# A change to a kernel

A Trainium2 kernel in raw Bass. Each change is traced through the code before it is run; then its result is given, and at the end why.

## The inputs

From the reference program:

~~~python
D_MODEL = 1024
BATCH = 1
SEQ = 512
DEPTH = 2
N_MIXERS = 2
EPS = 1e-6
Q_BLOCK = 128
NEG_INF = -1e30
MEM_LEN = 256
XATTN_HEADS = 4
XATTN_WIDTH = D_MODEL // 4
XATTN_HEAD_DIM = XATTN_WIDTH // XATTN_HEADS
TOKEN_MIX_WIDTH = D_MODEL - XATTN_WIDTH
QK_NOPE_DIM = 64
QK_ROPE_DIM = 32
QK_HEAD_DIM = QK_NOPE_DIM + QK_ROPE_DIM
V_HEAD_DIM = 64
MLA_HEADS = TOKEN_MIX_WIDTH // V_HEAD_DIM
Q_LORA_RANK = D_MODEL // 4
KV_LORA_RANK = D_MODEL // 8
MLA_IN = Q_LORA_RANK + KV_LORA_RANK + QK_ROPE_DIM
ROPE_THETA = 10000.0
POOL_WINDOWS = (2, 4, 8, 16)
POOL_GROUPS = len(POOL_WINDOWS)
POOL_GROUP_WIDTH = TOKEN_MIX_WIDTH // POOL_GROUPS
N_EXPERT_GROUPS = 4
EXPERTS_PER_GROUP = 8
N_EXPERTS = N_EXPERT_GROUPS * EXPERTS_PER_GROUP
TOP_K = 2
D_EXPERT = D_MODEL // 4
kernel_name = 'hybrid_mla_pool_memxattn_hmoe'
_drawn_inputs = setup_inputs
def setup_inputs(seed: int = 0) -> dict:
    key = jax.random.key(seed)
    ks = iter(jax.random.split(key, 32))
    f32 = jnp.float32
    n_mla = (DEPTH + 1) // 2
    n_pool = DEPTH // 2
    def w(shape, fan_in):
        return jax.random.normal(next(ks), shape, f32) * (fan_in ** -0.5)
    def gain(shape, s=0.05):
        return 1.0 + s * jax.random.normal(next(ks), shape, f32)
    x = jax.random.normal(next(ks), (BATCH, SEQ, D_MODEL), f32)
    mem = jax.random.normal(next(ks), (BATCH, MEM_LEN, D_MODEL), f32)
    offset = jax.random.randint(next(ks), (BATCH, 1), 0, 4096, dtype=jnp.int32)
    positions = (offset + jnp.arange(SEQ, dtype=jnp.int32)[None, :]).astype(jnp.int32)
    return {
        'x': x,
        'mem': mem,
        'positions': positions,
        'g_mix': gain((DEPTH, D_MODEL)),
        'w_in_mla': w((n_mla, D_MODEL, MLA_IN + XATTN_WIDTH), D_MODEL),
        'g_q_lat': gain((n_mla, Q_LORA_RANK)),
        'w_uq': w((n_mla, Q_LORA_RANK, MLA_HEADS * QK_HEAD_DIM), Q_LORA_RANK),
        'g_kv_lat': gain((n_mla, KV_LORA_RANK)),
        'w_ukv': w((n_mla, KV_LORA_RANK, MLA_HEADS * (QK_NOPE_DIM + V_HEAD_DIM)), KV_LORA_RANK),
        'w_in_pool': w((n_pool, D_MODEL, TOKEN_MIX_WIDTH + XATTN_WIDTH), D_MODEL),
        'w_pool_mix': w((n_pool, POOL_GROUPS, POOL_GROUP_WIDTH, POOL_GROUP_WIDTH), POOL_GROUP_WIDTH),
        'pool_scale': gain((n_pool, TOKEN_MIX_WIDTH), 0.1),
        'g_mem': gain((D_MODEL,)),
        'w_mem_kv': w((D_MODEL, 2 * XATTN_WIDTH), D_MODEL),
        'w_o': w((DEPTH, D_MODEL, D_MODEL), D_MODEL),
        'g_ffn': gain((DEPTH, D_MODEL)),
        'w_router_group': w((DEPTH, D_MODEL, N_EXPERT_GROUPS), D_MODEL),
        'b_router_group': 0.01 * jax.random.normal(next(ks), (DEPTH, N_EXPERT_GROUPS), f32),
        'w_router_expert': w((DEPTH, D_MODEL, N_EXPERTS), D_MODEL),
        'b_router_expert': 0.01 * jax.random.normal(next(ks), (DEPTH, N_EXPERTS), f32),
        'w_expert_gate': w((DEPTH, N_EXPERTS, D_MODEL, D_EXPERT), D_MODEL),
        'w_expert_up': w((DEPTH, N_EXPERTS, D_MODEL, D_EXPERT), D_MODEL),
        'w_expert_down': w((DEPTH, N_EXPERTS, D_EXPERT, D_MODEL), D_EXPERT),
        'g_final': gain((D_MODEL,)),
    }
def setup_inputs(seed=0):
    import zlib
    import numpy as np
    out = dict(_drawn_inputs(seed))
    spreads = {}
    factors = {'b_router_group': 6.074, 'g_mem': 3.908}
    for name, (base, spread) in spreads.items():
        noise = np.random.default_rng([zlib.crc32(name.encode()), seed]).standard_normal(out[name].shape)
        drawn = base * np.exp(spread * noise) if base else spread * noise
        out[name] = __import__('jax').numpy.asarray(drawn.astype(out[name].dtype))
    for name, factor in factors.items():
        out[name] = (out[name] * factor).astype(out[name].dtype)
    return out
~~~

## The kernel

This version passes the check below. Parts that the changes do not touch are left out, as marked.

~~~python
from contextlib import ExitStack
import numpy as np
import concourse.bass as bass
from concourse import mybir
F32 = mybir.dt.float32
F32R = mybir.dt.float32r
BF16 = mybir.dt.bfloat16
I32 = mybir.dt.int32
ALU = mybir.AluOpType
ACT = mybir.ActivationFunctionType
AX = mybir.AxisListType
P = 128
# ... lines 13 to 15 left out
WINDOWS = (2, 4, 8, 16)
XHEADS = 4
GROUPS = 4
PER_GROUP = 8
SLOTS = 64
RING = 4
NO_TOKEN = 1 << 20
def program(nc, x, mem, positions, g_mix, w_in_mla, g_q_lat, w_uq, g_kv_lat, w_ukv, w_in_pool, w_pool_mix,
            pool_scale, g_mem, w_mem_kv, w_o, g_ffn, w_router_group, b_router_group, w_router_expert,
            b_router_expert, w_expert_gate, w_expert_up, w_expert_down, g_final, out):
    S, D = x.shape[1:]
    M = mem.shape[1]
    NT, MT, KD = S // P, M // P, D // P
# ... lines 29 to 41 left out
    E = w_expert_gate.shape[1]
    FE = w_expert_gate.shape[3]
# ... lines 44 to 47 left out
    ROUNDS = S // SLOTS
    HALO = P + max(WINDOWS) - 1
# ... lines 50 to 53 left out
    with ExitStack() as ctx:
        place = {}
        def sb(name, shape, dt=F32):
            place[name] = nc.sbuf_base
            return ctx.enter_context(nc.sbuf_tensor(name, shape, dt))
# ... lines 59 to 61 left out
        def sem(name):
            if name not in sems:
                sems[name] = ctx.enter_context(nc.semaphore(name))
            return sems[name]
        xn_dram = [nc.dram_tensor(f"xn_rows_{l}", (S, D), F32, kind="Internal").ap() for l in range(2)]
        slot_dram = [nc.dram_tensor(f"slot_table_{l}", (S * E, 1), I32, kind="Internal").ap() for l in range(2)]
        y_dram = [nc.dram_tensor(f"expert_rows_{l}", (2 * S, D), F32, kind="Internal").ap() for l in range(2)]
        X = sb("X", [P, NT, D])
        XN = sb("XN", [P, NT, D])
        HT = sb("HT", [P, KD * S])
        WIN = sb("WIN", [P, KD * D])
        WE = sb("WE", [P, RING, 3 * KD * FE])
        T = sb("T", [P, 5376])
        MK = sb("MK", [P, XW // P, M])
        MV = sb("MV", [P, MT, XW])
        WR = sb("WR", [P, KD, NR])
        ident = sb("ident", [P, P])
        identb = sb("identb", [P, P], BF16)
        causal = sb("causal", [P, P], BF16)
# ... lines 81 to 86 stand in the diff
        slot_pos = sb("slot_pos", [P, 2 * NT], I32)
        SIDX = sb("SIDX", [P, ROUNDS * E], I32)
        INV = SIDX[:, 0:S * E // P]
        GIDX = sb("GIDX", [P, ROUNDS * E], I32)
        gidx = sb("gidx", [P, RING], I32)
        sidx = sb("sidx", [P, 2], I32)
        extra = sb("extra", [P, 1], I32)
        GN = sb("GN", [P, 3, KD])
        gq = sb("gq", [P, KQ])
# ... lines 96 to 99 left out
        def view(base, at, *shape):
            n = int(np.prod(shape))
            v = base[:, at:at + n]
            if len(shape) == 2:
                v = v.rearrange("p (a b) -> p a b", a=shape[0])
            if len(shape) == 3:
                v = v.rearrange("p (a b c) -> p a b c", a=shape[0], b=shape[1])
            return v
# ... lines 108 to 158 left out
        GU = 2 * KD * FE
        GU_HI = over("WIN", 0, "gate_up_hi", [P, 2, GU], F32R)
# ... lines 161 to 167 left out
        LS = view(T, 256, NT, GROUPS)
        EG = view(T, 272, NT, GROUPS)
        SC = view(T, 288, NT, PER_GROUP)
        OG = view(T, 320, NT, GROUPS)
        LE = view(T, 384, NT, E)
# ... lines 173 to 180 stand in the diff
        small = view(T, 1280, 64)
        CF = view(T, 1536, ROUNDS * E)
        banks = [ctx.enter_context(nc.psum_tensor(f"bank{i}", [P, 512], F32)) for i in range(8)]
        def bank(i, *shape):
            v = banks[i][:, :]
            if shape:
                v = v[:, 0:int(np.prod(shape))].rearrange("p (a b) -> p a b", a=shape[0])
            return v
        def wide(ap, *shape):
            return ap.to_broadcast(list(shape))
        def wait(eng, name, count):
            if not isinstance(count, int) or count > 0:
                eng.wait_ge(sem(name), count)
        def feat(w):
            return w.rearrange("(p k) n -> p (k n)", p=P)
        def row(v):
# ... lines 197 to 203 stand in the diff
        @block.sync
        def _(sp):
            for t in range(NT):
                sp.dma_start(X[:, t, :], x[0, t * P:(t + 1) * P, :]).then_inc(sem(f"x_in_{t}"), 16)
            for j, g in enumerate((g_mix[0], g_mem, g_mix[1])):
# ... lines 209 to 217 left out
            for l in range(2):
                sp.dma_start(slot_dram[l].rearrange("(p n) a -> p (n a)", p=P), INV).then_inc(sem("slot_cleared"), 16)
            def load_gate_up(l, u, e):
                for j, w in enumerate((w_expert_gate, w_expert_up)):
                    src = w[l, bass.ds(e, 1)].rearrange("a (p k) n -> p (a k n)", p=P)
                    sp.dma_start(WE[:, u, j * KD * FE:(j + 1) * KD * FE], src).then_inc(sem(f"gu_in_{u}"), 16)
            def load_down(l, u, e):
                src = w_expert_down[l, bass.ds(e, 1)].rearrange("a (p k) n -> p (a k n)", p=P)
                sp.dma_start(WE[:, u, GU:], src).then_inc(sem(f"down_in_{u}"), 16)
            for l in range(2):
# ... lines 228 to 239 left out
                else:
                    sp.wait_ge(sem("d_full"), 2 * len(WINDOWS))
# ... lines 242 to 247 left out
                    sp.dma_start(xn_dram[l][t * P:(t + 1) * P, :], XN[:, t, :]).then_inc(sem("xn_out"), 16)
                for u in range(2, RING):
# ... lines 250 to 259 stand in the diff
                    if not isinstance(e, int) or e >= 1:
                        sp.wait_ge(sem("y_full"), e)
# ... lines 262 to 267 left out
                sp.wait_ge(sem("y_full"), E - RING)
                load_down(l, RING - 1, E - 1)
# ... lines 270 to 275 stand in the diff
                                e = sp.snap(RING * q + u)
                                sp.wait_ge(sem("y_full"), sp.snap(E * r + RING * q + (E + u - RING + 1)))
# ... lines 278 to 280 left out
                for t in range(NT):
                    for j in range(2):
                        sp.dma_start(YL[t][:, j, :], y_dram[l][j * S + t * P:j * S + (t + 1) * P, :])\
# ... lines 284 to 298 left out
        def _(pool):
            steps = [0]
            def link(ins):
                steps[0] += 1
                ins.then_inc(sem("pool_step"), 1)
                pool.wait_ge(sem("pool_step"), steps[0])
# ... lines 305 to 313 left out
            pool.memset(INV, NO_TOKEN).then_inc(sem("inv_ready"), 1)
# ... lines 315 to 317 left out
            pool.affine_select(out=ident[:, :], in_=ident[:, :], compare_op=ALU.not_equal, fill=1.0, base=0,
                               pattern=[[-1, P]], channel_multiplier=1).then_inc(sem("constants"), 1)
# ... lines 320 to 326 left out
            link(pool.affine_select(out=identb[:, :], in_=identb[:, :], compare_op=ALU.not_equal, fill=1.0, base=0,
                                    pattern=[[-1, P]], channel_multiplier=1))
            link(pool.memset(causal[:, :], 0.0))
            link(pool.affine_select(out=causal[:, :], in_=causal[:, :], compare_op=ALU.is_ge, fill=NEG_INF, base=0,
                                    pattern=[[-1, P]], channel_multiplier=1))
            link(pool.memset(onesb[:, :], 1.0))
            link(pool.affine_select(out=before[:, :], in_=onesb[:, :], compare_op=ALU.is_gt, fill=0.0, base=0,
# ... lines 334 to 339 stand in the diff
                           allow_small_or_imprecise_dtypes=True))
            pool.iota(dest[:, :], pattern=[[S, 2], [P, NT]], base=0, channel_multiplier=1)\
# ... lines 342 to 364 left out
            def band_matrices():
                for g, w in enumerate(WINDOWS):
                    link(pool.memset(band[:, g, :], 1.0))
                    link(pool.affine_select(out=band[:, g, :], in_=band[:, g, :], compare_op=ALU.is_ge, fill=0.0,
                                            base=0, pattern=[[1, HALO]], channel_multiplier=-1))
                    link(pool.affine_select(out=band[:, g, :], in_=band[:, g, :], compare_op=ALU.is_gt, fill=0.0,
                                            base=w, pattern=[[-1, HALO]], channel_multiplier=1))
                    link(pool.iota(ramp[:, g, :], pattern=[[1, 16]], base=1, channel_multiplier=0,
                                   allow_small_or_imprecise_dtypes=True))
# ... lines 374 to 387 stand in the diff
                gather_bound = pool.to_reg(S - 1)
                scatter_bound = pool.to_reg(2 * S - 1)
                def settle():
                    pool.sem_inc(sem("pool_settled"), 1)
                def gather(u, e):
                    u %= RING
                    wait(pool, "xg_full", e - (RING - 1))
                    pool.tensor_copy(gidx[0:SLOTS, u:u + 1], GIDX[0:SLOTS, bass.ds(e, 1)])\
                        .then_inc(sem("gidx_set"), 1)
                    pool.wait_ge(sem("gidx_set"), e + 1)
                    settle()
                    pool.indirect_dma_start(
                        out=XG[0:SLOTS, u, :], out_offset=None, in_=xn_dram[l],
                        in_offset=bass.IndirectOffsetOnAxis(ap=gidx[0:SLOTS, u:u + 1], axis=0),
                        bounds_check=gather_bound, oob_is_err=False).then_inc(sem(f"xg_in{l}_{u}"), 16)
                def scatter(u, e, turn):
                    b = u % 2
                    wait(pool, f"scattered{l}_{b}", 16 * turn)
                    pool.tensor_copy(sidx[0:SLOTS, b:b + 1], SIDX[0:SLOTS, bass.ds(e, 1)])\
                        .then_inc(sem("sidx_set"), 1)
                    pool.wait_ge(sem("sidx_set"), e + 1)
# ... lines 409 to 411 left out
                    pool.indirect_dma_start(
                        out=y_dram[l], out_offset=bass.IndirectOffsetOnAxis(ap=sidx[0:SLOTS, b:b + 1], axis=0),
                        in_=YS[0:SLOTS, b, :], in_offset=None, bounds_check=scatter_bound, oob_is_err=False)\
# ... lines 415 to 420 stand in the diff
                with pool.Fori(0, E // RING - 2) as i:
# ... lines 422 to 426 left out
                pool.wait_ge(sem("extra_ready"), l + 1)
# ... lines 428 to 434 stand in the diff
                                e = pool.snap(E * r + RING * q + (E + u))
# ... lines 436 to 439 left out
                if l == 0:
                    for name in expert_counts:
# ... lines 442 to 460 left out
        def chunk(w, c):
            return w.rearrange("p (j n) -> p j n", j=2)[:, :, c * CHUNK // 2:(c + 1) * CHUNK // 2]
        @block.scalar
        def _(act):
# ... lines 465 to 512 left out
            def head_nope(s, h):
# ... lines 514 to 517 left out
                act.activation(kT[s][0:NOPE, :], bank(5)[0:NOPE, :], ACT.Copy).then_inc(sem("k_nope"), 1)
# ... lines 519 to 529 left out
            def head_pt(t, h):
                act.wait_ge(sem("p_T"), 4 * h + t + 1)
                wait(act, "o_done", 4 * h + t - 1)
# ... lines 533 to 539 left out
            for t in range(NT):
                act.wait_ge(sem("z_full"), 2 * t + 1)
                act.activation(ZS[:, t, 0:ZA], bank(2 + 2 * (t % 2))[:, 0:ZA], ACT.Copy).then_inc(sem("z_key"), 1)
# ... lines 543 to 553 left out
            for m in range(XW // P):
                act.wait_ge(sem("mk_full"), m + 1)
                act.activation(MK[:, m, :], bank(2 + m)[:, 0:M], ACT.Copy).then_inc(sem("mem_ready"), 1)
            act.wait_ge(sem("small_in"), 16 * 6)
            for k in range(KQ):
                act.wait_ge(sem("lat_T"), k + 1)
                act.activation(QLT[:, k, :], bank(k), ACT.Copy, scale=gq[:, k:k + 1]).then_inc(sem("lat_ready"), 1)
            act.wait_ge(sem("lat_T"), 3)
            act.activation(KVT, bank(2), ACT.Copy, scale=gkv[:, 0:1]).then_inc(sem("lat_ready"), 1)
            for t in range(NT):
                act.wait_ge(sem("v_full"), 2 * t + 1)
                act.activation(V[:, t, 0:MW // 2], bank(0)[:, 0:MW // 2], ACT.Copy).then_inc(sem("v_act"), 1)
# ... lines 566 to 583 left out
            head_step(0, H - 2, H - 3)
            head_step(1, H - 1, H - 2)
# ... lines 586 to 599 stand in the diff
                    wait(act, "y_full", e - 1)
                    for k in range(KF):
                        act.activation(DOWN_HI[:, b, k * D:(k + 1) * D], WE[:, u, GU + k * D:GU + (k + 1) * D],
                                       ACT.Copy).then_inc(sem("down_hi"), 1)
                def gate(u, e):
                    b = u % 2
                    act.wait_ge(sem("gu_full"), e + 1)
                    wait(act, "at_full", e - 1)
                    act.activation(SG[0:SLOTS, b, :], bank(2 + b)[0:SLOTS, 0:FE], ACT.Silu).then_inc(sem("sg_ready"), 1)
                def rows_hi(u, e):
                    b = u % 2
                    act.wait_ge(sem("xg_full"), e + 1)
                    wait(act, "gu_full", e - 1)
                    act.activation(XGT[:, b, 0, :], bank(b), ACT.Copy).then_inc(sem("x_hi"), 1)
                def hidden_hi(u, e):
                    b = u % 2
                    act.wait_ge(sem("at_full"), e + 1)
                    wait(act, "y_full", e - 1)
                    act.activation(AT[:, b, 0, :], bank(4 + b)[:, 0:KF * SLOTS], ACT.Copy).then_inc(sem("a_hi"), 1)
                def rows_out(u, e, turn):
                    b = u % 2
                    act.wait_ge(sem("y_full"), e + 1)
                    wait(act, f"scattered{l}_{b}", 16 * turn)
                    act.activation(YS[0:SLOTS, b, 0:D // 2], bank(6)[0:SLOTS, :], ACT.Copy).then_inc(sem("ys_act"), 1)
                def step(u, e, lap, turn, before, after, after_lap):
                    if after is not None:
                        split_gate_up(u + 1, after, after_lap)
                    gate(u, e)
                    if after is not None:
                        rows_hi(u + 1, after)
                    split_down(u, e, lap)
# ... lines 631 to 637 stand in the diff
                    step(e, e, 0, (e - 1) // 2, e - 1 if e else None, e + 1, (e + 1) // RING)
                with act.Fori(0, E // RING - 2) as i:
# ... lines 640 to 646 left out
                act.wait_ge(sem("extra_ready"), l + 1)
                rounds = act.value_load(extra[0:1, 0:1], min_val=0, max_val=ROUNDS - 1)
                with act.If(rounds > 0):
                    with act.Fori(0, rounds) as r:
                        with act.Fori(0, E // RING) as q:
                            for u in range(RING):
                                e = act.snap(E * r + RING * q + (E + u))
                                lap = act.snap(E // RING * r + q + E // RING)
                                split_gate_up(u, e, lap)
                                rows_hi(u, e)
                                gate(u, e)
                                split_down(u, e, lap)
# ... lines 659 to 668 stand in the diff
            experts(0)
            norm_squares(3)
            norm_turned(3)
            for t in range(NT):
                act.wait_ge(sem("zp_full"), 2 * t + 1)
                act.activation(U[:, t, 0:512], bank(2 + 2 * (t % 2)), ACT.Copy).then_inc(sem("u_act"), 1)
            act.wait_ge(sem("qcT_full1"), 1)
            act.activation(QCT1[:, 0, :], bank(0), ACT.Copy).then_inc(sem("qct_act"), 1)
            for j in range(0, 2 * len(WINDOWS), 2):
                act.wait_ge(sem("d_full"), j + 1)
                act.activation(dT[0:HW, j, :], bank(6)[0:HW, :], ACT.Copy, scale=1.0 / WINDOWS[j // 2])\
# ... lines 680 to 685 stand in the diff
            experts(1)
            norm_squares(5)
        @block.vector
        def _(dve):
            steps = [0]
            def link(ins):
                steps[0] += 1
                ins.then_inc(sem("dve_step"), 1)
                dve.wait_ge(sem("dve_step"), steps[0])
            def norm_tile(n, t):
# ... lines 696 to 701 left out
                if n in (2, 4, 5):
                    if t == 0:
                        dve.wait_ge(sem("gain_in"), 16 * ((n + 1) // 2))
                    g, done = (gfin, "fin") if n == 5 else (gain, "xn")
                    dve.scalar_tensor_tensor(out=XN[:, t, :], in0=X[:, t, :], scalar=r, in1=g, op0=ALU.mult,
                                             op1=ALU.mult).then_inc(sem(done), 1)
                else:
                    dve.tensor_scalar(XN[:, t, :], norm_source(n)[:, t, :], r, None, ALU.mult).then_inc(sem("xn"), 1)
# ... lines 710 to 721 left out
            def cross_attention(l):
# ... lines 723 to 734 left out
                for h in range(XHEADS):
# ... lines 736 to 748 left out
                    dve.tensor_tensor(XN[:, :, MW + h * XD:MW + (h + 1) * XD], bank(6 + p, NT, XD),
                                      wide(r, P, NT, XD), ALU.mult).then_inc(sem("xmix"), 1)
# ... lines 751 to 754 left out
            def residual(l):
                for t in range(NT):
                    for j in range(2):
                        dve.wait_ge(sem("o_full"), 2 * NT * l + 2 * t + j + 1)
# ... lines 759 to 764 stand in the diff
                    dve.wait_ge(sem("constants"), 4)
                    dve.wait_ge(sem("small_in"), 16 * 6)
                logits = bank(6, NT, NR)
                b = bias_r[:, l, :].rearrange("p (a n) -> p a n", a=1)
                link(dve.tensor_tensor(LG, logits, wide(b, P, NT, NR), ALU.add))
                def col(at, n=1):
                    return small[:, at:at + NT].rearrange("p (t a) -> p t a", a=1)
                def first_of(best_of, n, out_):
                    w = tie[:, 0:n].rearrange("p (a n) -> p a n", a=1)
                    link(dve.scalar_tensor_tensor(out=SC[:, :, 0:n], in0=best_of, scalar=0.0, in1=wide(w, P, NT, n),
                                                  op0=ALU.is_equal, op1=ALU.mult))
                    link(dve.tensor_reduce(small[:, 16:20], SC[:, :, 0:n], AX.X, ALU.max))
# ... lines 777 to 784 stand in the diff
                def og():
                    return OG.rearrange("p t (g a) -> p (t g) a", a=1)
                link(dve.tensor_copy(LE, LG[:, :, GROUPS:]))
                link(dve.tensor_tensor(by_group(LE), by_group(LE), wide(og(), P, NT * GROUPS, PER_GROUP), ALU.mult))
                link(dve.tensor_reduce(SEL, LE.rearrange("p t (g j) -> p t j g", g=GROUPS), AX.X, ALU.add))
                link(dve.tensor_reduce(small[:, 8:12], SEL, AX.X, ALU.max))
# ... lines 791 to 798 stand in the diff
                    for t in range(NT):
                        g = OG[:, t, :].rearrange("p (g a) -> p g a", a=1)
                        j = o[:, t, :].rearrange("p (a j) -> p a j", a=1)
                        ins = dve.tensor_tensor(a[:, t, :].rearrange("p (g j) -> p g j", g=GROUPS),
# ... lines 803 to 816 stand in the diff
                for j, a in enumerate((A1, A2)):
                    link(dve.tensor_tensor(PM, POS, a, ALU.mult))
                    with nc.allow_low_precision(reason="small whole numbers"):
# ... lines 820 to 838 stand in the diff
                        .then_inc(sem("gu_lo"), 1)
            def experts(l):
                def split_down(u, e):
                    u, b = u % RING, u % 2
                    for k in range(KF):
                        dve.wait_ge(sem("down_hi"), KF * e + k + 1)
                        at = slice(GU + k * D, GU + (k + 1) * D)
                        dve.tensor_tensor(W_LO[u][:, at], WE[:, u, at], DOWN_HI[:, b, k * D:(k + 1) * D].bitcast(F32),
                                          ALU.subtract).then_inc(sem("down_lo"), 1)
                def rows_lo(u, e):
                    b = u % 2
                    dve.wait_ge(sem("x_hi"), e + 1)
                    dve.tensor_tensor(XGT[:, b, 1, :], bank(b), XGT[:, b, 0, :].bitcast(F32), ALU.subtract)\
                        .then_inc(sem("x_lo"), 1)
# ... lines 853 to 862 left out
                def rows_out(u, e, turn):
                    b = u % 2
                    dve.wait_ge(sem("y_full"), e + 1)
                    wait(dve, f"scattered{l}_{b}", 16 * turn)
                    dve.tensor_copy(YS[0:SLOTS, b, D // 2:], bank(7)[0:SLOTS, :]).then_inc(sem("ys_dve"), 1)
# ... lines 868 to 886 left out
                rows_out(E - 1, E - 1, (E - 1) // 2)
# ... lines 888 to 893 stand in the diff
                                e = dve.snap(E * r + RING * q + (E + u))
                                split_gate_up(u, e)
# ... lines 896 to 949 left out
            for at, src, s in ((NOPE, cos, 1.0), (NOPE + HALF, cos, 1.0), (QKD, sin, -1.0), (QKD + HALF, sin, 1.0)):
                dve.tensor_scalar(tbl_tok[:, :, at:at + HALF], src, s, None, ALU.mult).then_inc(sem("tbl_ready"), 1)
# ... lines 952 to 960 left out
            dve.tensor_scalar(stat[:, 24:28], stat[:, 24:28], 1.0 / QR, EPS, ALU.mult, ALU.add).then_inc(sem("lat_var"), 1)
# ... lines 962 to 988 left out
            def head_rope(s, h):
                dve.wait_ge(sem("q_full"), h + 1)
                wait(dve, "scores_full", 3 * h)
# ... lines 992 to 997 left out
            def head_max(h):
                wait(dve, "probs", 4 * h)
# ... lines 1000 to 1004 left out
            def head_pt(t, h):
                dve.wait_ge(sem("p_T"), 4 * h + t + 1)
                wait(dve, "o_done", 4 * h + t - 3)
# ... lines 1008 to 1046 left out
            for t in range(NT):
# ... lines 1048 to 1050 left out
                dve.tensor_scalar(QC[:, t, :], b[:, MW - 512:512], XSCALE, None, ALU.mult).then_inc(sem("u_dve"), 1)
            dve.wait_ge(sem("qcT_full1"), 2)
            dve.tensor_copy(QCT1[:, 1, :], bank(1)).then_inc(sem("qct_dve"), 1)
            dve.wait_ge(sem("band_sums"), 1)
# ... lines 1055 to 1062 stand in the diff
                                             op0=ALU.mult, op1=ALU.add).then_inc(sem("bands_ready"), 1)
            for j in range(1, 2 * len(WINDOWS), 2):
                dve.wait_ge(sem("d_full"), j + 1)
                dve.tensor_scalar(dT[0:HW, j, :], bank(7)[0:HW, :], 1.0 / WINDOWS[j // 2], None, ALU.mult)\
# ... lines 1067 to 1081 left out
        def _(pe):
# ... lines 1083 to 1162 left out
            def router(l):
# ... lines 1164 to 1173 left out
                for t in range(NT + 1):
                    for s in range(min(t + 1, NT)):
# ... lines 1176 to 1181 stand in the diff
                def rows_T(u, e, lap):
                    u, b = u % RING, u % 2
                    pe.wait_ge(sem(f"xg_in{l}_{u}"), 16 * lap + 16)
                    wait(pe, "x_lo", e - 1)
                    settle()
                    for k in range(KD):
                        ins = pe.transpose(bank(b)[:, k * SLOTS:(k + 1) * SLOTS], XG[0:SLOTS, u, k:D:KD],
                                           ident[0:SLOTS, 0:SLOTS])
                    ins.then_inc(sem("xg_full"), 1)
                def gate_up(u, e):
                    u, b = u % RING, u % 2
                    pe.wait_ge(sem("x_lo"), e + 1)
                    wait(pe, "a_ready", e - 1)
# ... lines 1195 to 1203 left out
                    ins.then_inc(sem("gu_full"), 1)
                def hidden_T(u, e):
                    b = u % 2
                    pe.wait_ge(sem("a_ready"), e + 1)
                    wait(pe, "a_lo", e - 1)
# ... lines 1209 to 1213 left out
                def down(u, e):
# ... lines 1215 to 1217 left out
                    wait(pe, "ys_act", e)
                    wait(pe, "ys_dve", e)
# ... lines 1220 to 1246 left out
                pe.wait_ge(sem("extra_ready"), l + 1)
                rounds = pe.value_load(extra[0:1, 0:1], min_val=0, max_val=ROUNDS - 1)
                with pe.If(rounds > 0):
                    with pe.Fori(0, rounds) as r:
                        with pe.Fori(0, E // RING) as q:
                            for u in range(RING):
                                e = pe.snap(E * r + RING * q + (E + u))
                                lap = pe.snap(E // RING * r + q + E // RING)
# ... lines 1255 to 1326 left out
            def head_scores(s, h):
# ... lines 1328 to 1330 left out
                wait(pe, "probs", 4 * h)
# ... lines 1332 to 1339 left out
            def turn(t, p, h):
                pe.wait_ge(sem("probs"), 4 * h + t + 1)
                wait(pe, "pt_dve" if t % 2 == 0 else "pt_act", 2 * h + t // 2)
# ... lines 1343 to 1346 left out
            def product(t, h, col):
                pe.wait_ge(sem("pt_dve" if t % 2 == 0 else "pt_act"), 2 * h + t // 2 + 1)
                if t == 0:
                    wait(pe, "mixed", h)
# ... lines 1351 to 1396 left out
            for m in range(XW // P):
# ... lines 1398 to 1404 stand in the diff
                    pe.wait_ge(sem("d_act" if j % 2 == 0 else "d_dve"), j // 2)
                for t in range(NT):
# ... lines 1407 to 1411 left out
                    else:
                        end = min(S, t * P + HALO)
# ... lines 1414 to 1417 left out
            pe.wait_ge(sem("d_act"), len(WINDOWS))
            pe.wait_ge(sem("d_dve"), len(WINDOWS))
# ... lines 1420 to 1456 left out
~~~

## The check

Each version is built for the chip and then run in the instruction-level simulator with its race detector on. The run must end, and the outputs must be finite and agree with the reference within bounds. A version can fail by a data race, a semaphore race, a deadlock, NaN or inf, wrong values, a read of memory that it has not written, or a refusal by the build. The simulator fills memory that was never written with NaN and refuses most reads of bytes that still belong to an earlier tile. The race detector takes semaphore waits and drains, with what follows from them, as order. Queue order serves between TensorE's matmuls and transposes, except in the row-tile case below; on another engine it does not order a compute instruction's write after an earlier compute instruction's read, whatever the distance. It also counts as data races, when nothing orders them, two engines on one PSUM bank and 32-partition quadrant, reads included; two matmuls from different row tiles of one tiling mode into one bank and quadrant; and two Pool instructions in which different Q7 cores both read or both write the same 16 partitions, the cores being counted from each operand's start partition. A wait on an engine's compute instruction covers its earlier compute instructions. Most reads of SBUF or PSUM bytes last written under another tensor's name are refused, padding included.

## Change 1, to the kernel above

~~~diff
--- before.py
+++ after.py
@@ -81,6 +81,8 @@
         before = sb("before", [P, P], BF16)
         onesb = sb("onesb", [P, P], BF16)
         iota_e = sb("iota_e", [P, E])
+        iota_s = sb("iota_s", [P, SLOTS])
+        destf = sb("destf", [P, 2 * NT])
         tie = sb("tie", [P, PER_GROUP])
         thresh = sb("thresh", [P, ROUNDS - 1])
         dest = sb("dest", [P, 2 * NT], I32)
@@ -173,8 +175,9 @@
         SEL = view(T, 512, NT, PER_GROUP)
         O1 = view(T, 544, NT, PER_GROUP)
         O2 = view(T, 576, NT, PER_GROUP)
-        A1 = view(T, 640, NT, E)
-        A2 = view(T, 768, NT, E)
+        RH = view(T, 1792, 2, NT * 2, E).rearrange("p j (t v) e -> p j t v e", v=2)
+        A1, A2 = (RH[:, j, :, 1, :] for j in range(2))
+        RO = view(T, 2304, 2, NT * SLOTS).rearrange("p j (t s) -> p j t s", t=NT)
         POS = view(T, 896, NT, E)
         PM = view(T, 1024, NT, E)
         AB = T[:, 1152:1152 + NT * E // 2].bitcast(BF16).rearrange("p (t e) -> p t e", t=NT)
@@ -197,7 +200,7 @@
             return v.rearrange("(a n) -> a n", a=1)
         TILES = [0, NT] + [MT + NT * n for n in range(1, 5)]
         expert_counts = [f"{name}_{u}" for name in ("gu_in", "down_in") for u in range(RING)]
-        expert_counts += ["gidx_set", "sidx_set", "xg_full", "x_hi", "x_lo", "gu_hi",
+        expert_counts += ["sidx_in", "gidx_rest", "gidx_set", "sidx_set", "xg_full", "x_hi", "x_lo", "gu_hi",
                           "gu_lo", "down_hi", "down_lo", "gu_full", "sg_ready", "a_ready", "at_full", "a_hi", "a_lo",
                           "y_full", "ys_act", "ys_dve"]
         block = ctx.enter_context(nc.Block())
@@ -250,10 +253,6 @@
                     load_gate_up(l, u, u)
                     if u + 1 < RING:
                         load_down(l, u, u)
-                sp.wait_ge(sem("slot_scattered"), 16 * 2 * NT * (l + 1))
-                sp.dma_start(SIDX[0:SLOTS, :].rearrange("s (r e) -> s r e", r=ROUNDS),
-                             slot_dram[l].rearrange("(r s e) a -> s r (e a)", r=ROUNDS, s=SLOTS))\
-                    .then_inc(sem("sidx_in"), 16)
                 def load_ahead(u, e):
                     sp.wait_ge(sem("gu_full"), e + 1 if isinstance(e, int) else sp.snap(e + 1))
                     load_gate_up(l, u, e + RING if isinstance(e, int) else sp.snap(e + RING))
@@ -270,6 +269,10 @@
                 sp.wait_ge(sem("extra_ready"), l + 1)
                 rounds = sp.value_load(extra[0:1, 0:1], min_val=0, max_val=ROUNDS - 1)
                 with sp.If(rounds > 0):
+                    sp.wait_ge(sem("slot_scattered"), 16 * 2 * NT * (l + 1))
+                    sp.dma_start(SIDX[0:SLOTS, E:].rearrange("s (r e) -> s r e", r=ROUNDS - 1),
+                                 slot_dram[l].rearrange("(r s e) a -> s r (e a)", r=ROUNDS, s=SLOTS)[:, 1:, :])\
+                        .then_inc(sem("sidx_in"), 16)
                     with sp.Fori(0, rounds) as r:
                         with sp.Fori(0, E // RING) as q:
                             for u in range(RING):
@@ -334,6 +337,10 @@
                                     pattern=[[1, P]], channel_multiplier=-1))
             link(pool.iota(iota_e[:, :], pattern=[[1, E]], base=0, channel_multiplier=0,
                            allow_small_or_imprecise_dtypes=True))
+            link(pool.iota(iota_s[:, :], pattern=[[1, SLOTS]], base=0, channel_multiplier=0,
+                           allow_small_or_imprecise_dtypes=True))
+            link(pool.iota(destf[:, :], pattern=[[S, 2], [P, NT]], base=0, channel_multiplier=1,
+                           allow_small_or_imprecise_dtypes=True))
             link(pool.iota(tie[:, :], pattern=[[-1, PER_GROUP]], base=PER_GROUP, channel_multiplier=0,
                            allow_small_or_imprecise_dtypes=True))
             link(pool.iota(thresh[:, :], pattern=[[SLOTS, ROUNDS - 1]], base=SLOTS, channel_multiplier=0,
@@ -374,14 +381,6 @@
                     link(pool.tensor_scalar(ramp[:, g, :], ramp[:, g, :], float(w), None, ALU.min))
                 pool.tensor_copy(band0, band[:, :, 0:16]).then_inc(sem("band_sums"), 1)
             for l in range(2):
-                pool.wait_ge(sem("slot_cleared"), 16 * 2)
-                for c in range(2 * NT):
-                    if c % NT == 0:
-                        pool.wait_ge(sem("slot_pos_ready"), 2 * l + c // NT + 1)
-                    pool.indirect_dma_start(
-                        out=slot_dram[l], out_offset=bass.IndirectOffsetOnAxis(ap=slot_pos[:, c:c + 1], axis=0),
-                        in_=dest[:, c:c + 1], in_offset=None, bounds_check=S * E - 1, oob_is_err=False)\
-                        .then_inc(sem("slot_scattered"), 16)
                 pool.wait_ge(sem("router_full"), l + 1)
                 pool.wait_ge(sem("gidx_ready"), l + 1)
                 pool.wait_ge(sem("xn_out"), 16 * NT * (l + 1))
@@ -415,6 +414,13 @@
                         .then_inc(sem(f"scattered{l}_{b}"), 16)
                 for e in range(RING):
                     gather(e, e)
+                pool.wait_ge(sem("slot_cleared"), 16 * 2)
+                pool.wait_ge(sem("slot_pos_ready"), 2 * (l + 1))
+                for c in range(2 * NT):
+                    pool.indirect_dma_start(
+                        out=slot_dram[l], out_offset=bass.IndirectOffsetOnAxis(ap=slot_pos[:, c:c + 1], axis=0),
+                        in_=dest[:, c:c + 1], in_offset=None, bounds_check=S * E - 1, oob_is_err=False)\
+                        .then_inc(sem("slot_scattered"), 16)
                 for e in range(RING):
                     gather(e, e + RING)
                     scatter(e, e, e // 2)
@@ -428,7 +434,9 @@
                 rounds = pool.value_load(extra[0:1, 0:1], min_val=0, max_val=ROUNDS - 1)
                 for b in range(2):
                     pool.wait_ge(sem(f"scattered{l}_{b}"), 16 * E // 2)
+                pool.wait_ge(sem("slot_scattered"), 16 * 2 * NT * (l + 1))
                 with pool.If(rounds > 0):
+                    pool.wait_ge(sem("gidx_rest"), 1)
                     with pool.Fori(0, rounds) as r:
                         with pool.Fori(0, E // RING) as q:
                             for u in range(RING):
@@ -586,14 +594,14 @@
             head_pt(1, H - 1)
             head_pt(3, H - 1)
             mix_turned(0)
+            def split_gate_up(u, e, lap):
+                u, b = u % RING, u % 2
+                act.wait_ge(sem(f"gu_in_{u}"), 32 * lap + 32)
+                wait(act, "gu_full", e - 1)
+                for c in range(4):
+                    act.activation(chunk(GU_HI[:, b, :], c), chunk(WE[:, u, 0:GU], c), ACT.Copy)\
+                        .then_inc(sem("gu_hi"), 1)
             def experts(l):
-                def split_gate_up(u, e, lap):
-                    u, b = u % RING, u % 2
-                    act.wait_ge(sem(f"gu_in_{u}"), 32 * lap + 32)
-                    wait(act, "gu_full", e - 1)
-                    for c in range(4):
-                        act.activation(chunk(GU_HI[:, b, :], c), chunk(WE[:, u, 0:GU], c), ACT.Copy)\
-                            .then_inc(sem("gu_hi"), 1)
                 def split_down(u, e, lap):
                     u, b = u % RING, u % 2
                     act.wait_ge(sem(f"down_in_{u}"), 16 * lap + 16)
@@ -631,7 +639,6 @@
                     if before is not None:
                         rows_out(u - 1, before, turn)
                     hidden_hi(u, e)
-                split_gate_up(0, 0, 0)
                 rows_hi(0, 0)
                 act.wait_ge(sem("xn_out"), 16 * NT * (l + 1))
                 for e in range(RING):
@@ -659,10 +666,11 @@
                                 hidden_hi(u, e)
                                 rows_out(u, e, act.snap(E // 2 * r + 2 * q + (E + u) // 2))
             def router(l):
-                act.wait_ge(sem("group_logits"), l + 1)
-                act.activation(EG, LS, ACT.Exp).then_inc(sem("group_exp"), 1)
-                act.wait_ge(sem("second"), l + 1)
-                act.activation(small[:, 4:8], small[:, 0:4], ACT.Exp).then_inc(sem("second_exp"), 1)
+                act.wait_ge(sem("to_exponentiate"), 2 * l + 1)
+                act.activation(EG, LS, ACT.Exp).then_inc(sem("router_exps"), 1)
+                act.wait_ge(sem("to_exponentiate"), 2 * l + 2)
+                act.activation(small[:, 4:8], small[:, 0:4], ACT.Exp).then_inc(sem("router_exps"), 1)
+            split_gate_up(0, 0, 0)
             norm_squares(2)
             norm_turned(2)
             router(0)
@@ -680,6 +688,7 @@
                     .then_inc(sem("d_act"), 1)
             cross_attention(1)
             mix_turned(1)
+            split_gate_up(0, 0, 0)
             norm_squares(4)
             norm_turned(4)
             router(1)
@@ -759,6 +768,8 @@
                         part = X[:, t, j * 512:(j + 1) * 512]
                         dve.tensor_tensor(part, bank(2 + (2 * t + j) % 4), part, ALU.add).then_inc(sem("o_added"), 1)
                     norm_tile(2 * l + 2, t)
+                    if t + 1 < NT:
+                        split_gate_up(0, 0, ((0, 1), (2,), (3,))[t])
             def router(l):
                 dve.wait_ge(sem("router_full"), l + 1)
                 if l == 0:
@@ -777,8 +788,8 @@
                     link(dve.tensor_tensor(out_, SC[:, :, 0:n], wide(col(16), P, NT, n), ALU.is_equal))
                 link(dve.tensor_reduce(small[:, 8:12], LG[:, :, 0:GROUPS], AX.X, ALU.max))
                 dve.tensor_tensor(LS, LG[:, :, 0:GROUPS], wide(col(8), P, NT, GROUPS), ALU.subtract)\
-                    .then_inc(sem("group_logits"), 1)
-                dve.wait_ge(sem("group_logits"), l + 1)
+                    .then_inc(sem("to_exponentiate"), 1)
+                dve.wait_ge(sem("to_exponentiate"), 2 * l + 1)
                 first_of(LS, GROUPS, OG)
                 def by_group(ap):
                     return ap.rearrange("p t (g j) -> p (t g) j", g=GROUPS)
@@ -791,8 +802,8 @@
                 link(dve.tensor_tensor(SEL, SEL, wide(col(8), P, NT, PER_GROUP), ALU.subtract))
                 first_of(SEL, PER_GROUP, O1)
                 link(dve.scalar_tensor_tensor(out=SEL, in0=O1, scalar=NEG_INF, in1=SEL, op0=ALU.mult, op1=ALU.add))
-                dve.tensor_reduce(small[:, 0:4], SEL, AX.X, ALU.max).then_inc(sem("second"), 1)
-                dve.wait_ge(sem("second"), l + 1)
+                dve.tensor_reduce(small[:, 0:4], SEL, AX.X, ALU.max).then_inc(sem("to_exponentiate"), 1)
+                dve.wait_ge(sem("to_exponentiate"), 2 * l + 2)
                 link(dve.tensor_tensor(SEL, SEL, wide(col(0), P, NT, PER_GROUP), ALU.subtract))
                 first_of(SEL, PER_GROUP, O2)
                 for o, a in ((O1, A1), (O2, A2)):
@@ -803,14 +814,37 @@
                                                 wide(g, P, GROUPS, PER_GROUP), wide(j, P, GROUPS, PER_GROUP), ALU.mult)
                 link(ins)
                 dve.tensor_tensor(AB, A1, A2, ALU.add).then_inc(sem("assigned"), 1)
-                dve.wait_ge(sem("group_exp"), l + 1)
+                dve.wait_ge(sem("router_exps"), 2 * l + 1)
                 link(dve.tensor_reduce(small[:, 12:16], EG, AX.X, ALU.add))
-                dve.wait_ge(sem("second_exp"), l + 1)
+                dve.wait_ge(sem("router_exps"), 2 * l + 2)
                 link(dve.scalar_tensor_tensor(out=small[:, 20:24], in0=small[:, 4:8], scalar=1.0, in1=small[:, 12:16],
                                               op0=ALU.add, op1=ALU.mult))
                 link(dve.reciprocal(wtok[:, 0, :], small[:, 20:24]))
                 link(dve.tensor_tensor(wtok[:, 1, :], wtok[:, 0, :], small[:, 4:8], ALU.mult))
+                for j, a in enumerate((A1, A2)):
+                    d = destf[:, j * NT:(j + 1) * NT].rearrange("p (t a) -> p t a", a=1)
+                    link(dve.tensor_tensor(RH[:, j, :, 0, :], a, wide(d, P, NT, E), ALU.mult))
                 dve.wait_ge(sem("ranks_full"), l + 1)
+                for j, a in enumerate((A1, A2)):
+                    link(dve.tensor_tensor(PM, bank(7, NT, E), a, ALU.mult))
+                    link(dve.tensor_reduce(small[:, 40 + 4 * j:44 + 4 * j], PM, AX.X, ALU.add))
+                    i = iota_s[:, :].rearrange("p (a s) -> p a s", a=1)
+                    dve.tensor_tensor(RO[:, j, :, :], wide(i, P, NT, SLOTS), wide(col(40 + 4 * j), P, NT, SLOTS),
+                                      ALU.is_equal).then_inc(sem("slot_onehots"), 1)
+                link(dve.tensor_reduce(small[:, 24:25], banks[7][:, NT * E:(NT + 1) * E], AX.X, ALU.max))
+                link(dve.tensor_scalar(small[:, 32:32 + ROUNDS - 1], thresh[:, :], small[:, 24:25], None, ALU.is_lt))
+                with nc.allow_low_precision(reason="small whole numbers"):
+                    dve.tensor_reduce(extra[:, 0:1], small[:, 32:32 + ROUNDS - 1], AX.X, ALU.add)\
+                        .then_inc(sem("extra_ready"), 1)
+                dve.wait_ge(sem("table_full"), l + 1)
+                if l == 0:
+                    dve.wait_ge(sem("slot_cleared"), 16 * 2)
+                table = bank(5, 2, E)[0:SLOTS]
+                link(dve.tensor_copy(CF[0:SLOTS, 0:E], table[:, 0, :]))
+                link(dve.scalar_tensor_tensor(out=CF[0:SLOTS, 0:E], in0=table[:, 1, :], scalar=-float(NO_TOKEN),
+                                              in1=CF[0:SLOTS, 0:E], op0=ALU.mult, op1=ALU.add))
+                link(dve.tensor_scalar(SIDX[0:SLOTS, 0:E], CF[0:SLOTS, 0:E], float(NO_TOKEN), None, ALU.add))
+                tokens_of(0, E).then_inc(sem("gidx_ready"), 1)
                 ie = iota_e[:, :].rearrange("p (a e) -> p a e", a=1)
                 link(dve.scalar_tensor_tensor(out=POS, in0=bank(7, NT, E), scalar=float(E), in1=wide(ie, P, NT, E),
                                               op0=ALU.mult, op1=ALU.add))
@@ -820,19 +854,13 @@
                         dve.tensor_reduce(slot_pos[:, j * NT:(j + 1) * NT], PM, AX.X, ALU.add)\
                             .then_inc(sem("slot_pos_ready"), 1)
                     dve.wait_ge(sem("slot_pos_ready"), 2 * l + j + 1)
-                link(dve.tensor_reduce(small[:, 24:25], banks[7][:, NT * E:(NT + 1) * E], AX.X, ALU.max))
-                link(dve.tensor_scalar(small[:, 32:32 + ROUNDS - 1], thresh[:, :], small[:, 24:25], None, ALU.is_lt))
-                with nc.allow_low_precision(reason="small whole numbers"):
-                    dve.tensor_reduce(extra[:, 0:1], small[:, 32:32 + ROUNDS - 1], AX.X, ALU.add)\
-                        .then_inc(sem("extra_ready"), 1)
-                split_gate_up(0, 0)
-                dve.wait_ge(sem("sidx_in"), 16 * (l + 1))
-                link(dve.tensor_scalar(CF[0:SLOTS, :], SIDX[0:SLOTS, :], float(S), -float(S), ALU.is_ge, ALU.mult))
-                dve.tensor_tensor(GIDX[0:SLOTS, :], SIDX[0:SLOTS, :], CF[0:SLOTS, :], ALU.add)\
-                    .then_inc(sem("gidx_ready"), 1)
-            def split_gate_up(u, e):
+            def tokens_of(a, b):
+                c = slice(a, b)
+                link(dve.tensor_scalar(CF[0:SLOTS, c], SIDX[0:SLOTS, c], float(S), -float(S), ALU.is_ge, ALU.mult))
+                return dve.tensor_tensor(GIDX[0:SLOTS, c], SIDX[0:SLOTS, c], CF[0:SLOTS, c], ALU.add)
+            def split_gate_up(u, e, quarters=range(4)):
                 u, b = u % RING, u % 2
-                for c in range(4):
+                for c in quarters:
                     dve.wait_ge(sem("gu_hi"), 4 * e + c + 1)
                     w = chunk(WE[:, u, 0:GU], c)
                     dve.tensor_tensor(chunk(W_LO[u][:, 0:GU], c), w, chunk(GU_HI[:, b, :].bitcast(F32), c), ALU.subtract)\
@@ -888,6 +916,8 @@
                 dve.wait_ge(sem("extra_ready"), l + 1)
                 rounds = dve.value_load(extra[0:1, 0:1], min_val=0, max_val=ROUNDS - 1)
                 with dve.If(rounds > 0):
+                    dve.wait_ge(sem("sidx_in"), 16)
+                    tokens_of(E, ROUNDS * E).then_inc(sem("gidx_rest"), 1)
                     with dve.Fori(0, rounds) as r:
                         with dve.Fori(0, E // RING) as q:
                             for u in range(RING):
@@ -1055,8 +1085,8 @@
             link(dve.reciprocal(ramp, ramp))
             for g, w in enumerate(WINDOWS):
                 dve.scalar_tensor_tensor(out=band0[:, g, :], in0=ramp[:, g, :], scalar=float(w), in1=band0[:, g, :],
-                                         op0=ALU.mult, op1=ALU.mult).then_inc(sem("band_scaled"), 1)
-            dve.wait_ge(sem("band_scaled"), len(WINDOWS))
+                                         op0=ALU.mult, op1=ALU.mult).then_inc(sem("bands_ready"), 1)
+            dve.wait_ge(sem("bands_ready"), len(WINDOWS))
             for g, w in enumerate(WINDOWS):
                 for m, n in ((band, P), (band0, 16)):
                     dve.scalar_tensor_tensor(out=m[:, g, 0:n], in0=ident[:, 0:n], scalar=-float(w), in1=m[:, g, 0:n],
@@ -1176,6 +1206,13 @@
                         ins = pe.matmul(banks[7][:, t * E:(t + 1) * E], (before if s == t else onesb)[:, :], AB[:, s, :],
                                         start=(s == 0), stop=(s == min(t, NT - 1)))
                 ins.then_inc(sem("ranks_full"), 1)
+                for j in range(2):
+                    pe.wait_ge(sem("slot_onehots"), 2 * l + j + 1)
+                    for t in range(NT):
+                        ins = pe.matmul(bank(5)[0:SLOTS, 0:2 * E], RO[:, j, t, :],
+                                        RH[:, j, t, :, :].rearrange("p v e -> p (v e)"),
+                                        start=(j == 0 and t == 0), stop=(j == 1 and t == NT - 1))
+                ins.then_inc(sem("table_full"), 1)
             def experts(l):
                 def settle():
                     pe.sem_inc(sem("pe_settled"), 1)
@@ -1398,7 +1435,7 @@
                 for t in range(NT):
                     ins = pe.transpose(bank(m)[:, t * P:(t + 1) * P], QC[:, t, m * P:(m + 1) * P], ident[:, :])
                 ins.then_inc(sem("qcT_full1"), 1)
-            pe.wait_ge(sem("bands_ready"), 2 * len(WINDOWS))
+            pe.wait_ge(sem("bands_ready"), 3 * len(WINDOWS))
             for j in range(2 * len(WINDOWS)):
                 g, b = j // 2, bank(6 + j % 2)[0:HW, :]
                 if j >= 2:
~~~

### Trace

1. The hunks in order.
- Tiles: `iota_s` [128,64] and `destf` [128,8] are added, 288 bytes per partition.
- T views: `A1`/`A2` move from 640/768 into `RH` (1792 to 2304); `RO` is new (2304 to 2816).
- `expert_counts`: gains `sidx_in` and `gidx_rest`.
- SP: the `SIDX` load moves into the If and covers columns 32 to 255.
- Pool: two iotas; the slot scatters move behind four gathers; new waits on `slot_scattered` and `gidx_rest`.
- ACT: `split_gate_up(0,0,0)` moves ahead of `norm_squares(2)` and `(4)`; router semaphores merge.
- DVE residual: quarters of that split run between tiles.
- DVE router: one-hots, table read, `SIDX`/`GIDX` columns 0 to 31, and slot positions later. Its experts get `tokens_of(E, ROUNDS*E)`.
- Bands: `band_scaled` folds into `bands_ready`.
- PE: eight table matmuls into bank 5, and a band wait of 12.

2. Semaphore supply. Removed names: `group_logits`, `group_exp`, `second`, `second_exp`, `band_scaled`. Added names: `to_exponentiate`, `router_exps`, `slot_onehots`, `table_full`, `gidx_rest`. Five leave and five arrive.

3. Space. The large tiles total 50432 words: X, XN and HT 4096 each, WIN 8192, WE 24576, T 5376. The total cannot be formed, because lines 96 to 99 are unseen. Growth is 72 words.

4. Are the views legal? `RH` is 2·8·32 = 512 words and `RO` is 2·256 = 512, ending at 2816 of 5376. `CF` spans 1536 to 1792. `small` uses 40 to 47, beyond 32 to 38. No two router views overlap.

5. Are the iotas ready? They are linked on Pool before the `dest` iota. The DVE waits on `constants` 4 once before its router; the increment on the continued `dest` line is unseen. The `tie` and `thresh` iotas sit in the same linked run between them, so readiness follows the same chain.

6. Table values. A token's rank is the sum of `bank(7)*a`, for example rank 5 of expert 9. `RO` marks slot 5, and the matmul gives the destination in column 9 and 1 in column 41. Ranks of both choices come from `AB = A1+A2`, so a (slot, expert) pair gets at most one term. Ranks of 64 or more match no slot.
- Filled slot: d − 2^20, then + 2^20, gives d exactly in fp32.
- Empty slot: 0 + 2^20 = NO_TOKEN, as the cleared table held.
- `tokens_of` subtracts 512 where the value is at least 512, as the old formula did. The values agree.

7. Table matmuls. The output is 64 partitions by 64 columns of one bank, K is 128, operands are fp32. `start` is only on j=0,t=0 and `stop` on j=1,t=3, so one group accumulates. By the Trainium skill's PSUM page, the first matmul's flag clears the bits of the whole bank over the written quadrants; no other open group in bank 5 appears.

8. Is bank 5 free? The last output tile uses 2+(7%4) = 5, read by the residual on the DVE. PE waits on `slot_onehots`, incremented by the DVE after that read. The next printed user is `bank(4 + b)` for e=1; `hidden_T` first waits `a_ready` 2, from the DVE after its table reads. Bank 7 is read late by `POS`, while `down` needs the hidden chain, which depends on `x_lo` from the DVE after the router. Both banks close on DVE increments.

9. Exponent counts. In layer l, `to_exponentiate` reaches 2l+1, then 2l+2, both from the DVE; ACT answers with `router_exps` in the same order. Layer 1 waits for 3 and 4. No foreign increment can meet them.

10. Bands. Four scalings and eight later operations give 12 = `3 * len(WINDOWS)`. The DVE's own wait at 4 precedes the other eight increments.

11. Early split: can it deadlock? ACT waits `gu_in_0` ≥ 32; `wait(act, "gu_full", -1)` is skipped. The DVE waits `gu_hi` 1 and 2 after tile 0, then 3, then 4. The printed SP loop loads slots 2 and 3 after `xn_out`; slots 0 and 1 must be loaded earlier, in the left-out lines 242 to 247 or before. If so, no cycle exists. Calls for t=0,1,2 cover quarters 0 to 3 once.

12. Does `GU_HI` strike live WIN bytes? b=0 writes 4096 words of WIN. ACT reaches the split after `mix_turned`, which follows the projections and attention whose weights sit there. Whether the output weights or `gain` also lie there is left out. Slots 2 and 3 being loaded only after the norm fits output weights in WE, but proves nothing.

13. Layer 1 stale counts: could `gu_in_0` still hold layer-0 counts at the split? Pool resets them at the end of l=0. ACT has passed the layer-1 pooling reads, and PE needed `bands_ready`, which follows `band_sums` from Pool. The call position of `band_matrices` is left out, but it is needed only for layer 1.

14. `SIDX` and `INV` share bytes. The DVE writes columns 0 to 31 after `slot_cleared` 32, so the clearing DMAs have read `INV`. The SP load follows `slot_scattered`, which Pool starts only after `slot_cleared`. Pool reads columns 0 to 31 after `gidx_ready`; extra-round columns after `gidx_rest`, which follows `sidx_in`.

15. Moved scatters. After four gathers Pool waits `slot_pos_ready` 2(l+1); the DVE produces it without needing Pool. In layer 0, 8 scatters give 128 = 16·2·4. Pool waits for 128 before the If, so layer 1 cannot overwrite `slot_pos` under a running DMA, and its increments cannot meet layer 0's wait. The resets of `sidx_in` and `gidx_rest` follow Pool's wait on `gidx_rest`.

16. Work after `gidx_ready`: `POS` (896 to 1024), `PM` (to 1152) and `A1`/`A2` (1792 to 2304) are now used while gathers run. Could an expert buffer in T be written then? `SG`, `AT` and `YS` wait on chains through DVE experts work. Only `XG` and `XGT[:, 0, 0, :]` can be early. Their placement is left out; Pool's wait on `router_full` before gathers suggests HT for `XG`. The 512 words of `XGT` would have to touch those ranges.

17. Forecast. No printed line yields a fault. The riskiest new access is the late read of `A1`/`A2` and `POS` beside the first gather and `rows_hi(0,0)`; the remaining DVE work is ordered ahead of the later writes of `SG`, `AT` and `YS` by `x_lo`. A data race through an unseen placement is the main alternative. A pass is expected.

Verdict before the run: it passes the check (chance of passing: 69 in 100).

### Result

The version deadlocked.

~~~text
DeadlockException: Deadlock detected!
simulate(): machine quiescent with 64 timeline(s) still parked — deadlock:
  core 0 I-1135: parked on SemWait { wait: SyncWait { sync_type: semaphore, id: 150, ant_name: Some("router_full"), wait_mode: sem_ge_imm, wait_value: Some(2), wait_reg: None }, receive_overhead_ns: 8 }
  core 0 I-2331: parked on SemWait { wait: SyncWait { sync_type: semaphore, id: 223, ant_name: Some("x_moe"), wait_mode: sem_ge_imm, wait_value: Some(1), wait_reg: None }, receive_overhead_ns: 8 }
  core 0 I-290: parked on SemWait { wait: SyncWait { sync_type: semaphore, id: 139, ant_name: Some("d_full"), wait_mode: sem_ge_imm, wait_value: Some(8), wait_reg: None }, receive_overhead_ns: 0 }
  core 0 I-4090: parked on SemWait { wait: SyncWait { sync_type: semaphore, id: 229, ant_name: Some("dve_step"), wait_mode: sem_ge_imm, wait_value: Some(73), wait_reg: None }, receive_overhead_ns: 7 }
[cut]
~~~

## Trying a fix

In the message, I-4090 waits for `dve_step` 73; others wait for `router_full` 2, `x_moe` 1 and `d_full` 8. The list is cut. Only the Vector engine's `link` uses `dve_step`, and its target `steps[0]` grows while the kernel is built. Change 1 calls `tokens_of(E, ROUNDS * E)` inside `dve.If(rounds > 0)`, and `tokens_of` holds a `link`. When `rounds` is 0 the increment is skipped but the target has grown, so the next link outside waits one too high forever, likely `dve.reciprocal(ramp, ramp)`. The bands, `d_full` and layer 1 then stall. A repair needs order between the two operations without touching `steps`. `gidx_rest` already lives only in that branch and is reset between layers: count both operations there and let Pool wait for 2. No other printed branch holds a `link`.

~~~diff
--- before.py
+++ after.py
@@ -437,5 +437,5 @@
                 pool.wait_ge(sem("slot_scattered"), 16 * 2 * NT * (l + 1))
                 with pool.If(rounds > 0):
-                    pool.wait_ge(sem("gidx_rest"), 1)
+                    pool.wait_ge(sem("gidx_rest"), 2)
                     with pool.Fori(0, rounds) as r:
                         with pool.Fori(0, E // RING) as q:
@@ -845,5 +845,5 @@
                                               in1=CF[0:SLOTS, 0:E], op0=ALU.mult, op1=ALU.add))
                 link(dve.tensor_scalar(SIDX[0:SLOTS, 0:E], CF[0:SLOTS, 0:E], float(NO_TOKEN), None, ALU.add))
-                tokens_of(0, E).then_inc(sem("gidx_ready"), 1)
+                tokens_of(0, E, link).then_inc(sem("gidx_ready"), 1)
                 ie = iota_e[:, :].rearrange("p (a e) -> p a e", a=1)
                 link(dve.scalar_tensor_tensor(out=POS, in0=bank(7, NT, E), scalar=float(E), in1=wide(ie, P, NT, E),
@@ -855,7 +855,10 @@
                             .then_inc(sem("slot_pos_ready"), 1)
                     dve.wait_ge(sem("slot_pos_ready"), 2 * l + j + 1)
-            def tokens_of(a, b):
+            def rest_link(ins):
+                ins.then_inc(sem("gidx_rest"), 1)
+                dve.wait_ge(sem("gidx_rest"), 1)
+            def tokens_of(a, b, ordered):
                 c = slice(a, b)
-                link(dve.tensor_scalar(CF[0:SLOTS, c], SIDX[0:SLOTS, c], float(S), -float(S), ALU.is_ge, ALU.mult))
+                ordered(dve.tensor_scalar(CF[0:SLOTS, c], SIDX[0:SLOTS, c], float(S), -float(S), ALU.is_ge, ALU.mult))
                 return dve.tensor_tensor(GIDX[0:SLOTS, c], SIDX[0:SLOTS, c], CF[0:SLOTS, c], ALU.add)
             def split_gate_up(u, e, quarters=range(4)):
@@ -918,5 +921,5 @@
                 with dve.If(rounds > 0):
                     dve.wait_ge(sem("sidx_in"), 16)
-                    tokens_of(E, ROUNDS * E).then_inc(sem("gidx_rest"), 1)
+                    tokens_of(E, ROUNDS * E, rest_link).then_inc(sem("gidx_rest"), 1)
                     with dve.Fori(0, rounds) as r:
                         with dve.Fori(0, E // RING) as q:
~~~

With the branch skipped, `dve_step` and `steps[0]` stay equal. With it taken, `gidx_rest` goes to 1, the Vector engine waits, the second operation makes it 2, and Pool waits for 2 before any reset. No semaphore and no tile is added. The remaining risk is a fault that the deadlock hid in layer 1, mainly the early split into `GU_HI` or a reused range of `T`; layer 0 got through the same steps, which weighs for a pass. Chance of passing: 86 in 100.

The patched version passed the check.

The run confirms that the deadlock is gone and that the race detector reports nothing; it was not run on a chip. The patch cures the fault and gives up none of change 1: the order between the two operations is as before, now counted on `gidx_rest`. The Vector engine's wait for a `dve_step` that never came fits a branch skipped in layer 0. Whether any run took the branch is not printed, so the taken branch, with `rest_link` and Pool's wait for 2, is not proven. That `dve.reciprocal(ramp, ramp)` was the stalled link was a guess at left-out lines. The message shows `x_moe` still below 1, which by its name points to an earlier link, before layer 0's expert output is added to `X`; the lines that use `x_moe` are left out, so this too is inferred.

## Why change 1 failed

The rule comes from the code: a wait whose target is a Python counter holds only if every increment counted before it is executed. A wait that is also reached when a runtime `If` is skipped must therefore not count an increment made only inside that branch, unless the skipped path makes it up. Before change 1 the `link` on the `CF` line stood in `router`, which runs unconditionally, so `steps[0]` and `dve_step` agreed.

A chip would hang too: the Trainium skill's debugging page names unsatisfiable semaphore waits as a usual cause of hangs. Not run.

The trace in hindsight. No step visited the `link` that the change put under `with dve.If(rounds > 0)`. Step 1 listed `tokens_of(E, ROUNDS*E)` in the DVE's experts, step 6 checked its arithmetic, and step 14 checked its data order through `sidx_in` and `gidx_rest`; none counted `dve_step`. Step 15 says that "The resets of `sidx_in` and `gidx_rest` follow Pool's wait on `gidx_rest`", which describes the taken branch; with the branch skipped neither count moves, so the resets are no fault there. What the skipped branch does to `dve_step` was never traced.

Step 17's "No printed line yields a fault" was therefore false: the printed `link` body and the new call inside the If were enough to find it.

The data race named as the alternative in step 17 was not reported, and the patched version keeps those late reads of `A1`, `A2` and `POS`. The recounted sums in steps 2, 3 and 10 stand.

To carry over. When a change moves a helper under a runtime `If`, look inside it for waits whose target is a counter kept in Python, and trace the branch not taken: unless the skipped path makes it up, a skipped increment leaves every later wait whose target counts it out of reach.
